# A change to a kernel

A Trainium2 kernel in Tile for eight cores. Each change is traced through the code before it is run; then its result is given, and at the end why.

## The inputs

From the reference program:

~~~python
D_MODEL = 2048
BATCH = 1
SEQ = 256
DEPTH = 1
HEAD_DIM = 128
N_HEADS_MOBA = 8
N_HEADS_DIL = 8
W_MOBA = N_HEADS_MOBA * HEAD_DIM
W_DIL = N_HEADS_DIL * HEAD_DIM
MOBA_BLOCK = 256
MOBA_TOPK = 3
MOBA_Q_CHUNK = 32
DIL_PATTERNS = ((128, 1), (512, 4), (2048, 16))
N_GROUPS = 4
EXPERTS_PER_GROUP = 8
N_EXPERTS = N_GROUPS * EXPERTS_PER_GROUP
EXPERT_TOPK = 2
D_EXPERT = D_MODEL // 4
MOE_BLOCK = 128
RMS_EPS = 1e-6
IN_COLS = 3 * W_MOBA + 3 * W_DIL + 2 * D_MODEL
kernel_name = "hybrid_moba_dilated_hmoe_block"
_drawn_inputs = setup_float32
def setup_float32(seed: int = 0) -> dict:
    key = jax.random.key(0)
    ks = jax.random.split(key, 16)
    D = D_MODEL
    L = DEPTH
    def nrm(k, shape, scale):
        return jax.random.normal(k, shape, jnp.float32) * scale
    return {
        "x": nrm(ks[0], (BATCH, SEQ, D), 1.0),
        "norm1_g": 1.0 + nrm(ks[1], (L, D), 0.02),
        "w_in": nrm(ks[2], (L, D, IN_COLS), D ** -0.5),
        "b_gates": nrm(ks[3], (L, 2 * D), 0.01),
        "w_out_moba": nrm(ks[4], (L, W_MOBA, D), W_MOBA ** -0.5),
        "w_out_dil": nrm(ks[5], (L, W_DIL, D), W_DIL ** -0.5),
        "w_o": nrm(ks[6], (L, D, D), D ** -0.5),
        "norm2_g": 1.0 + nrm(ks[7], (L, D), 0.02),
        "w_group": nrm(ks[8], (L, D, N_GROUPS), D ** -0.5),
        "b_group": nrm(ks[9], (L, N_GROUPS), 0.01),
        "w_expert": nrm(ks[10], (L, D, N_EXPERTS), D ** -0.5),
        "b_expert": nrm(ks[11], (L, N_EXPERTS), 0.01),
        "w_gate": nrm(ks[12], (L, N_EXPERTS, D, D_EXPERT), D ** -0.5),
        "w_up": nrm(ks[13], (L, N_EXPERTS, D, D_EXPERT), D ** -0.5),
        "w_down": nrm(ks[14], (L, N_EXPERTS, D_EXPERT, D), D_EXPERT ** -0.5),
        "norm_f_g": 1.0 + nrm(ks[15], (D,), 0.02),
    }
def setup_float32(seed=0):
    import zlib
    import numpy as np
    out = dict(_drawn_inputs(seed))
    spreads = {}
    factors = {'b_gates': 24.957,
     'b_group': 38.689,
     'b_expert': 13.622,
     'norm_f_g': 20.637,
     'norm1_g': 2.784,
     'norm2_g': 5.056}
    for name, (base, spread) in spreads.items():
        noise = np.random.default_rng([zlib.crc32(name.encode()), seed]).standard_normal(out[name].shape)
        drawn = base * np.exp(spread * noise) if base else spread * noise
        out[name] = __import__('jax').numpy.asarray(drawn.astype(out[name].dtype))
    for name, factor in factors.items():
        out[name] = (out[name] * factor).astype(out[name].dtype)
    return out
def setup_inputs():
    return {k: jnp.asarray(v).astype(jnp.bfloat16) for k, v in setup_float32(0).items()}
~~~

## The kernel

This version passes the check below.

~~~python
import numpy as np
import concourse.bass as bass
from concourse import mybir
F32, F16, BF = mybir.dt.float32, mybir.dt.float16, mybir.dt.bfloat16
ALU = mybir.AluOpType
ACT = mybir.ActivationFunctionType
AX = mybir.AxisListType
GROUPS = [list(range(8))]
NEG = -1.0e30
EPS = 1e-6
CAP = 64
DEPTH = 3
WARM_O = 10
WARM_T = 16
WARM_X = 34
def input_shard_spec():
    a = ("core_a", "core_b", "hbm")
    return {
        "w_out_moba": (None, None, a),
        "w_out_dil": (None, None, a),
        "w_o": (None, None, a),
        "w_group": (None, a, None),
        "w_expert": (None, a, None),
        "w_gate": (None, a, None, None),
        "w_up": (None, a, None, None),
        "w_down": (None, a, None, None),
    }
def _tables():
    p = np.arange(128)[:, None]
    k = np.arange(128)[None, :]
    per = np.zeros((8, 128, 320), np.float16)
    slope = np.zeros((8, 2), np.float32)
    s = 2.0 ** (-8.0 * np.arange(1, 17) / 16)
    sm, sd = s[0::2], s[1::2]
    for c in range(8):
        for blk, d in ((0, p - k), (1, p - k + 128)):
            if c < 4:
                cnt = (d >= 0) * 1
            else:
                cnt = (((d >= 0) & (d <= 128)) * 1 + ((d >= 0) & (d % 4 == 0)) + ((d >= 0) & (d % 16 == 0)))
            per[c, :, blk * 128:(blk + 1) * 128] = cnt
        for h in range(2):
            slope[c, h] = -(sm[2 * c + h] if c < 4 else sd[2 * (c - 4) + h])
        for i in range(2):
            for a in range(16):
                per[c, c * 16 + a, 256 + i * 32 + 2 * a + i] = 1.0
    com = np.zeros((128, 320), np.float16)
    com[:, 0:128] = ((p % 32) == (k % 32))
    com[:, 128:192] = np.where(np.arange(64) < CAP, np.arange(64), -5)[None, :]
    com[:, 192:256] = np.arange(64)[None, :]
    for i in range(2):
        for q in range(128):
            com[q, 256 + i * 32 + 2 * (q % 16) + i] = 1.0
    sel4 = np.zeros((4, 128), np.float16)
    for b in range(4):
        sel4[b, b * 32:(b + 1) * 32] = 1.0
    return per, slope, com, sel4
def kernel(tc, ins, outs):
    nc = tc.nc
    out = outs[0]
    per_np, slope_np, com_np, sel4_np = _tables()
    per_d = nc.inline_tensor(per_np, name="per_core_tab")
    slope_d = nc.inline_tensor(slope_np, name="slope_tab")
    sel4_d = nc.inline_tensor(sel4_np, name="sel4_tab")
    com_d = nc.inline_tensor(com_np, name="common_tab")
    pid = nc.sync.partition_id()
    vpid = nc.vector.partition_id()
    pool = tc.alloc_tile_pool(name="sb", bufs=1)
    wk = tc.alloc_tile_pool(name="wk", bufs=2)
    wp = tc.alloc_tile_pool(name="wp", bufs=14)
    pp = tc.alloc_tile_pool(name="pp", bufs=6, space=bass.MemoryType.PSUM)
    pz = tc.alloc_tile_pool(name="pz", bufs=1, space=bass.MemoryType.PSUM)
    scratch = pz.tile([128, 512], F32, name="scratch")
    def ps_tile(name="ps"):
        return pp.tile([128, 512], F32, name=name, tag="ps")
    def keep_warm(n):
        for _ in range(n):
            nc.tensor.matmul(scratch[:], lhsT=ones16[:], rhs=ones16[:].unsqueeze(1).to_broadcast([128, 4, 128]), start=True, stop=True)
    x_sb = pool.tile([128, 2, 2048], BF, name="x_sb", tag="T4")
    g1v = pool.tile([16, 128], BF, name="g1v")
    nc.sync.dma_start(out=x_sb[:, 0, :], in_=ins["x"][0, 0:128, :])
    nc.scalar.dma_start(out=g1v[:], in_=ins["norm1_g"][0].rearrange("(j p) -> j p", p=128))
    nc.sync.dma_start(out=x_sb[:, 1, :], in_=ins["x"][0, 128:256, :])
    dist = pool.tile([128, 2, 128], F32, name="dist", tag="b2")
    nc.gpsimd.iota(dist[:], pattern=[[128, 2], [-1, 128]], base=0, channel_multiplier=1, allow_small_or_imprecise_dtypes=True)
    tiny = pool.tile([128, 2], F32, name="tiny")
    nc.vector.memset(tiny[:], 0.0)
    nc.scalar.activation(tiny[:, 0:1], tiny[:, 1:2], ACT.Tanh)
    ones16 = pool.tile([128, 128], F16, name="ones16")
    nc.vector.memset(ones16[:], 1.0)
    com = pool.tile([128, 320], F16, name="com")
    BO16 = com[:, 0:128]
    iota64 = com[:, 128:192]
    iota_all = com[:, 192:256]
    vec = pool.tile([22, 128], BF, name="vec")
    perm_d = pool.tile([128, 4, 128], F32, name="perm_d", tag="b1")
    perm = pool.tile([128, 4, 128], BF, name="perm")
    per = pool.tile([128, 320], F16, name="per")
    slope = pool.tile([128, 2], F32, name="slope")
    sel4 = pool.tile([4, 128], F16, name="sel4")
    wrb = pool.tile([128, 2, 36], BF, name="wrb")
    rbv = pool.tile([1, 36], BF, name="rbv")
    gfv = pool.tile([4, 512], BF, name="gfv")
    small = [
        lambda: nc.sync.dma_start(out=per[:], in_=per_d[bass.ds(pid, 1), :, :].rearrange("o p n -> (o p) n")),
        lambda: nc.sync.dma_start(out=slope[:], in_=slope_d[bass.ds(pid, 1), :].rearrange("o n -> (o n)").partition_broadcast(128)),
        lambda: nc.sync.dma_start(out=vec[0:16, :], in_=ins["norm2_g"][0].rearrange("(j p) -> j p", p=128)),
        lambda: nc.sync.dma_start(out=vec[16:18, :], in_=ins["b_gates"][0, bass.ds(pid * 256, 256)].rearrange("(j p) -> j p", p=128)),
        lambda: nc.sync.dma_start(out=vec[18:20, :], in_=ins["b_gates"][0, bass.ds(pid * 256 + 2048, 256)].rearrange("(j p) -> j p", p=128)),
        lambda: nc.sync.dma_start(out=vec[20:22, :], in_=ins["norm2_g"][0, bass.ds(pid * 256, 256)].rearrange("(j p) -> j p", p=128)),
        lambda: nc.sync.dma_start(out=wrb[:, :, 0:4], in_=ins["w_group"][0].rearrange("(j p) n -> p j n", p=128)),
        lambda: nc.sync.dma_start(out=wrb[:, :, 4:36], in_=ins["w_expert"][0].rearrange("(j p) n -> p j n", p=128)),
        lambda: nc.sync.dma_start(out=rbv[:, 0:4], in_=ins["b_group"][0].partition_broadcast(1)),
        lambda: nc.sync.dma_start(out=rbv[:, 4:36], in_=ins["b_expert"][0].partition_broadcast(1)),
        lambda: nc.sync.dma_start(out=gfv[:], in_=ins["norm_f_g"].rearrange("(b n) -> b n", b=4)),
        lambda: nc.sync.dma_start(out=sel4[:], in_=sel4_d[:]),
        lambda: nc.sync.dma_start(out=com[:], in_=com_d[:]),
    ]
    stream = []
    def sdma(out, in_, depth=DEPTH):
        ins_ = nc.sync.dma_start(out=out, in_=in_)
        if len(stream) >= depth:
            tc.add_manual_dep(ins_.ins, stream[-depth].ins.name,
                              mybir.DependencyInfo(mybir.DependencyClass.Sync, mybir.DependencyReason.DATA),
                              reason="bound the queue that exchanges wait behind")
        stream.append(ins_)
        if small and len(stream) > 1:
            small.pop(0)()
        return ins_
    def wchunk(src, name, parts=2):
        t = wp.tile([128, 16, 256], BF, name=name, tag="w")
        n = 16 // parts
        for q in range(parts):
            sdma(t[:, q * n:(q + 1) * n, :], src[:, q * n:(q + 1) * n, :])
        return t
    def win(col):
        return ins["w_in"][0, :, bass.ds(col, 256)].rearrange("(j p) n -> p j n", p=128)
    qbase = (pid // 4) * 2048 + pid * 256
    wq = wchunk(win(qbase), "wq")
    wkk = wchunk(win(qbase + 1024), "wkk")
    wv = wchunk(win(qbase + 2048), "wv")
    wgm = wchunk(win(pid * 256 + 6144), "wgm")
    wgd = wchunk(win(pid * 256 + 8192), "wgd")
    wout = wp.tile([128, 16, 256], BF, name="wout", tag="w")
    sdma(wout[:, 0:8, :], ins["w_out_moba"][0].rearrange("(j p) n -> p j n", p=128))
    sdma(wout[:, 8:16, :], ins["w_out_dil"][0].rearrange("(j p) n -> p j n", p=128))
    wo = wchunk(ins["w_o"][0].rearrange("(j p) n -> p j n", p=128), "wo")
    def gate_up(e):
        g = ins["w_gate"][0, e].rearrange("(j p) n -> p j n", p=128)
        u = ins["w_up"][0, e].rearrange("(j p) n -> p j n", p=128)
        gs, us = [], []
        for q in range(2):
            gs.append(wchunk(g[:, :, q * 256:(q + 1) * 256], f"wg{e}{q}"))
            us.append(wchunk(u[:, :, q * 256:(q + 1) * 256], f"wu{e}{q}"))
        return gs, us
    def wdown(e):
        return ins["w_down"][0, e].rearrange("(j p) n -> p j n", p=128)
    wgu, wd = [], {}
    for e in range(4):
        wgu.append(gate_up(e))
        if e < 2:
            for q in range(2):
                t = wp.tile([128, 2, 4, 512], BF, name=f"wd{e}{q}", tag="w")
                for qq in range(2):
                    b = q * 2 + qq
                    sdma(t[:, qq], wdown(e)[:, :, b * 512:(b + 1) * 512])
                    wd[e, b] = t[:, qq]
    for b in range(4):
        t = wp.tile([128, 2, 4, 512], BF, name=f"wd23{b}", tag="w")
        for e in (2, 3):
            n = 2 if e == 3 and b == 3 else 1
            w = 512 // n
            for q in range(n):
                sdma(t[:, e - 2, :, q * w:(q + 1) * w], wdown(e)[:, :, b * 512 + q * w:b * 512 + (q + 1) * w], DEPTH if b < 3 else 3 + e + q)
            wd[e, b] = t[:, e - 2]
    ET = mybir.EngineType
    order = tc.manual_schedule(engines={ET.PE, ET.Pool, ET.DVE, ET.Activation})
    order.__enter__()
    idbf = pool.tile([128, 128], BF, name="idbf")
    nc.vector.tensor_scalar(idbf[:], dist[:, 0, :], 0.0, None, ALU.is_equal)
    id32 = pool.tile([128, 128], F32, name="id32")
    nc.gpsimd.tensor_copy(id32[:], idbf[:])
    id16 = pool.tile([128, 128], F16, name="id16")
    nc.gpsimd.tensor_copy(id16[:], idbf[:])
    id16 = id16[:]
    nc.gpsimd.iota(perm_d[:], pattern=[[-1, 2], [128, 2], [-2, 128]], base=0, channel_multiplier=1, allow_small_or_imprecise_dtypes=True)
    nc.gpsimd.tensor_scalar(perm[:], perm_d[:], 0.0, 2.0, ALU.is_equal, ALU.mult)
    ones32 = pool.tile([128, 128], F32, name="ones32")
    nc.gpsimd.memset(ones32[:], 1.0)
    mhalf = pool.tile([128, 2], F32, name="mhalf")
    nc.gpsimd.memset(mhalf[:], -0.5)
    keep_warm(5)
    nc.vector.tensor_copy(tiny[:, 0:1], dist[:, 0, bass.ds(vpid * 4, 1)])
    hT = pool.tile([128, 16, 256], F16, name="hT", tag="T1")
    g1T = pool.tile([128, 16], F32, name="g1T")
    pv = ps_tile()
    nc.tensor.transpose(pv[:].bitcast(BF)[:, 0:16], g1v[:], idbf[0:16, 0:16])
    nc.vector.tensor_copy(g1T[:], pv[:].bitcast(BF)[:, 0:16])
    ss = pool.tile([128, 2], F32, name="ss")
    junk = [pool.tile([128, 2048], BF, name=f"junk{i}", tag=f"ysb{i}") for i in range(2)]
    for i in range(2):
        for jb in range(2):
            ps = ps_tile()
            psb = ps[:].bitcast(BF).rearrange("p (j t) -> p j t", j=8)
            for jj in range(8):
                j = jb * 8 + jj
                nc.tensor.transpose(psb[:, jj, :], x_sb[:, i, j * 128:(j + 1) * 128], idbf[:])
            if (i, jb) != (0, 1):
                nc.vector.tensor_tensor(
                    hT[:, jb * 8:jb * 8 + 8, i * 128:(i + 1) * 128], psb,
                    g1T[:, jb * 8:jb * 8 + 8].unsqueeze(2).to_broadcast([128, 8, 128]), ALU.mult)
            else:
                for jj in range(8):
                    nc.scalar.activation(hT[:, 8 + jj, i * 128:(i + 1) * 128], psb[:, jj, :], ACT.Copy, scale=g1T[:, 8 + jj:9 + jj])
    nc.scalar.activation(junk[0][:], x_sb[:, 0, :], ACT.Square, accum_out=ss[:, 0:1])
    nc.vector.scalar_tensor_tensor(junk[1][:], x_sb[:, 1, :], 1.0, x_sb[:, 1, :], ALU.mult, ALU.mult, accum_out=ss[:, 1:2])
    rs = pool.tile([128, 2], F32, name="rs")
    nc.vector.tensor_scalar(rs[:], ss[:], 1.0 / 2048.0, EPS, ALU.mult, ALU.add)
    nc.gpsimd.tensor_tensor(rs[:], rs[:], mhalf[:], ALU.pow)
    logc = pool.tile([128, 256], F32, name="logc", tag="b7")
    lt = pool.tile([128, 256], F32, name="lt", tag="b6")
    nc.gpsimd.tensor_scalar(logc[:], per[:, 0:256], 1.5, float(np.log(2.0)), ALU.is_gt, ALU.mult)
    nc.gpsimd.tensor_scalar(lt[:], per[:, 0:256], 2.5, float(np.log(1.5)), ALU.is_gt, ALU.mult)
    nc.gpsimd.tensor_tensor(logc[:], logc[:], lt[:], ALU.add)
    nc.gpsimd.tensor_scalar(lt[:], per[:, 0:256], 0.5, NEG, ALU.is_lt, ALU.mult)
    nc.gpsimd.tensor_tensor(logc[:], logc[:], lt[:], ALU.add)
    U16 = pool.tile([128, 128], F16, name="U16")
    nc.gpsimd.tensor_scalar(U16[:], dist[:, 0, :], 0.0, None, ALU.is_lt)
    U16 = U16[:]
    def two(ps):
        return ps[:].rearrange("p (h t) -> p h t", h=2)
    def proj_half(ps, w, h):
        for j in range(16):
            nc.tensor.matmul(ps[:, h * 256:(h + 1) * 256], lhsT=w[:, j, h * 128:(h + 1) * 128], rhs=hT[:, j, :], start=j == 0, stop=j == 15)
    qT = pool.tile([128, 2, 256], F32, name="qT", tag="b3")
    kT = pool.tile([128, 2, 256], F32, name="kT", tag="b4")
    vt = pool.tile([128, 2, 256], F16, name="vt", tag="b5")
    psq, psk = ps_tile(), ps_tile()
    for h in range(2):
        proj_half(psq, wq, h)
    proj_half(psk, wkk, 0)
    psr = ps_tile()
    for i in range(2):
        d32 = wk.tile([128, 128], F32, name="d32", tag="ta")
        nc.vector.tensor_scalar(d32[:], id32[:], rs[:, i:i + 1], None, ALU.mult)
        nc.tensor.matmul(psr[:, i * 128:(i + 1) * 128], lhsT=ones32[:], rhs=d32[:], start=True, stop=True)
    R = pool.tile([128, 256], F32, name="R")
    nc.scalar.copy(R[:], psr[:, 0:256])
    Rb = R[:].unsqueeze(1).to_broadcast([128, 2, 256])
    nc.vector.tensor_tensor(qT[:], two(psq), Rb, ALU.mult)
    proj_half(psk, wkk, 1)
    for h in range(2):
        nc.vector.tensor_tensor(kT[:, h, :], psk[:, h * 256:(h + 1) * 256], R[:], ALU.mult)
    psv = ps_tile()
    def vhalf(i):
        for j in range(16):
            nc.tensor.matmul(psv[:, i * 256:(i + 1) * 256], lhsT=hT[:, j, i * 128:(i + 1) * 128], rhs=wv[:, j, :], start=j == 0, stop=j == 15)
        nc.scalar.activation(vt[:, i, :], psv[:, i * 256:(i + 1) * 256], ACT.Copy, scale=rs[:, i:i + 1])
    pv = ps_tile()
    pvb = pv[:].bitcast(BF)
    nc.tensor.transpose(pvb[:, 0:22], vec[:], idbf[0:22, 0:22])
    vT = pool.tile([128, 22], F32, name="vT")
    nc.scalar.copy(vT[:], pvb[:, 0:22])
    hbg = pool.tile([128, 4], F32, name="hbg")
    nc.gpsimd.tensor_scalar(hbg[:], vT[:, 16:20], 0.5, None, ALU.mult)
    bias = pool.tile([128, 2, 3, 128], F32, name="bias", tag="b1")
    for h in range(2):
        nc.vector.scalar_tensor_tensor(bias[:, h, 1:3, :], dist[:], slope[:, h:h + 1],
                                       logc[:].rearrange("p (b k) -> p b k", b=2), ALU.mult, ALU.add)
        nc.gpsimd.tensor_copy(bias[:, h, 0, :], bias[:, h, 1, :])
    SC = 128.0 ** -0.5
    vhalf(0)
    mine_o = pool.tile([128, 2, 256], F16, name="mine_o")
    pT, p16s = [], []
    for h in range(2):
        ps = ps_tile()
        nc.tensor.matmul(ps[:, 0:128], lhsT=qT[:, h, 0:128], rhs=kT[:, h, 0:128], start=True, stop=True)
        nc.tensor.matmul(ps[:, 128:256], lhsT=qT[:, h, 128:256], rhs=kT[:, h, 128:256], start=True, stop=True)
        nc.tensor.matmul(ps[:, 256:384], lhsT=qT[:, h, 128:256], rhs=kT[:, h, 0:128], start=True, stop=True)
        s_sb = wk.tile([128, 384], F32, name="s_sb")
        nc.vector.scalar_tensor_tensor(s_sb[:], ps[:, 0:384], SC, bias[:, h].rearrange("p b k -> p (b k)"), ALU.mult, ALU.add)
        nm = wk.tile([128, 3], F32, name="nm")
        nc.vector.tensor_reduce(nm[:, 0:1], s_sb[:, 0:128], AX.X, ALU.max, negate=True)
        nc.vector.tensor_reduce(nm[:, 1:2], s_sb[:, 128:384], AX.X, ALU.max, negate=True)
        l = wk.tile([128, 2], F32, name="l")
        pe = wk.tile([128, 384], F32, name="pe")
        nc.scalar.activation(pe[:, 0:128], s_sb[:, 0:128], ACT.Exp, bias=nm[:, 0:1], accum_out=l[:, 0:1])
        nc.scalar.activation(pe[:, 128:384], s_sb[:, 128:384], ACT.Exp, bias=nm[:, 1:2], accum_out=l[:, 1:2])
        p16s.append((pe, l))
    vhalf(1)
    psg = [ps_tile(), None]
    proj_half(psg[0], wgm, 0)
    for h in range(2):
        pe, l = p16s[h]
        rl = wk.tile([128, 2], F32, name="rl")
        nc.vector.reciprocal(rl[:], l[:])
        p16 = wk.tile([128, 384], F16, name="p16")
        nc.vector.tensor_scalar(p16[:, 0:128], pe[:, 0:128], rl[:, 0:1], None, ALU.mult)
        nc.vector.tensor_scalar(p16[:, 128:384], pe[:, 128:384], rl[:, 1:2], None, ALU.mult)
        pst = ps_tile()
        pst16 = pst[:].bitcast(F16)
        for b in range(3):
            nc.tensor.transpose(pst16[:, b * 128:(b + 1) * 128], p16[:, b * 128:(b + 1) * 128], id16)
        t = wk.tile([128, 384], F16, name="pT")
        if h == 0:
            nc.scalar.copy(t[:], pst16[:, 0:384])
        else:
            nc.vector.tensor_copy(t[:], pst16[:, 0:384])
        pT.append(t)
    for h in range(2):
        pso = ps_tile()
        hs = slice(h * 128, (h + 1) * 128)
        nc.tensor.matmul(pso[:, 0:128], lhsT=vt[:, 0, hs], rhs=pT[h][:, 0:128], start=True, stop=True)
        nc.tensor.matmul(pso[:, 128:256], lhsT=vt[:, 1, hs], rhs=pT[h][:, 128:256], start=True, stop=False)
        nc.tensor.matmul(pso[:, 128:256], lhsT=vt[:, 0, hs], rhs=pT[h][:, 256:384], start=False, stop=True)
        if h == 0:
            nc.scalar.copy(mine_o[:, h, :], pso[:, 0:256])
        else:
            nc.vector.tensor_copy(mine_o[:, h, :], pso[:, 0:256])
    gates = []
    def gate(gi):
        gt = pool.tile([128, 2, 256], F32, name=f"gate{gi}", tag=f"b{6 + gi}")
        for jj in range(2):
            nc.vector.tensor_tensor(gt[:, jj, :], psg[gi][:, jj * 256:(jj + 1) * 256], R[:], ALU.mult)
            nc.scalar.activation(gt[:, jj, :], gt[:, jj, :], ACT.Tanh, scale=0.5, bias=hbg[:, gi * 2 + jj:gi * 2 + jj + 1])
        gates.append(gt)
    all_o = pool.tile([128, 8, 512], F16, name="all_o", tag="T2")
    with tc.collective(replica_groups=GROUPS, shared_outs=[all_o[:]], sems=1) as cc:
        (sem,) = cc.sems
        cc.remote_dma_broadcast_einops(all_o[:], mine_o[:].rearrange("p h t -> p (h t)"), remote_sem=sem, repeat="R p f -> S p R f")
        cc.wait_inc(sem, 16, acquire=[all_o[:]])
    proj_half(psg[0], wgm, 1)
    psg[1] = ps_tile()
    for h in range(2):
        proj_half(psg[1], wgd, h)
    gate(0)
    gate(1)
    psb = ps_tile()
    nc.tensor.matmul(psb[:], lhsT=sel4[:], rhs=gfv[:], start=True, stop=True)
    gf = pool.tile([128, 512], BF, name="gf")
    nc.scalar.copy(gf[:], psb[:])
    psb = ps_tile()
    nc.tensor.matmul(psb[:, 0:36], lhsT=ones16[0:1, :], rhs=rbv[:], start=True, stop=True)
    rb = pool.tile([128, 36], F32, name="rb")
    nc.scalar.copy(rb[:], psb[:, 0:36])
    keep_warm(WARM_O)
    mine_t = pool.tile([128, 2, 256], F16, name="mine_t")
    for jj in range(2):
        psy = ps_tile()
        for gi in range(2):
            for hh in range(8):
                r, h = gi * 4 + hh // 2, hh % 2
                nc.tensor.matmul(psy[:, gi * 256:(gi + 1) * 256], lhsT=wout[:, gi * 8 + hh, jj * 128:(jj + 1) * 128], rhs=all_o[:, r, h * 256:(h + 1) * 256], start=hh == 0, stop=hh == 7)
        ta = wk.tile([128, 256], F32, name="ta", tag="ta")
        tb = wk.tile([128, 256], F32, name="tb", tag="tb")
        nc.vector.scalar_tensor_tensor(ta[:], gates[0][:, jj, :], 1.0, psy[:, 0:256], ALU.add, ALU.mult)
        nc.vector.scalar_tensor_tensor(tb[:], gates[1][:, jj, :], 1.0, psy[:, 256:512], ALU.add, ALU.mult)
        nc.vector.tensor_tensor(mine_t[:, jj, :], ta[:], tb[:], ALU.add)
    all_t = pool.tile([128, 8, 512], F16, name="all_t", tag="T3")
    with tc.collective(replica_groups=GROUPS, shared_outs=[all_t[:]], sems=1) as cc:
        (sem,) = cc.sems
        cc.remote_dma_broadcast_einops(all_t[:], mine_t[:].rearrange("p h t -> p (h t)"), remote_sem=sem, repeat="R p f -> S p R f")
        cc.wait_inc(sem, 16, acquire=[all_t[:]])
    all_t5 = all_t[:].rearrange("p r (j t i) -> p r j t i", j=2, i=2)
    ppid = nc.tensor.partition_id()
    psxs = [ps_tile(), ps_tile()]
    for i in range(2):
        for blk in range(2):
            nc.tensor.matmul(psxs[i][:, 0:256], lhsT=perm[:, i * 2 + blk, :], rhs=x_sb[:, blk, bass.ds(ppid * 256, 256)], start=blk == 0, stop=False)
    keep_warm(WARM_T)
    wr32 = pool.tile([128, 2, 36], F32, name="wr32")
    nc.gpsimd.tensor_tensor(wr32[:], wrb[:], vT[:, 20:22].unsqueeze(2).to_broadcast([128, 2, 36]), ALU.mult)
    I32 = mybir.dt.int32
    mine_x = pool.tile([128, 2, 256], F16, name="mine_x")
    mine_l = pool.tile([128, 2, 40], I32, name="mine_l")
    nc.gpsimd.memset(mine_l[:].bitcast(F32), 0.0)
    all_x = pool.tile([128, 2, 8, 256], F16, name="all_x")
    all_l = pool.tile([128, 8, 80], I32, name="all_l")
    x1 = pool.tile([128, 2, 256], F32, name="x1", tag="b2")
    x1T = pool.tile([128, 2, 256], F32, name="x1T", tag="b1")
    extra = pool.tile([128, 2, 2048], F16, name="extra", tag="T4")
    with tc.collective(replica_groups=GROUPS, shared_outs=[all_x[:], all_l[:]], sems=3) as cc:
        for i in range(2):
            psx = psxs[i]
            for r in range(8):
                for jj in range(2):
                    nc.tensor.matmul(psx[:, 0:256], lhsT=all_t5[:, r, jj, :, i], rhs=wo[:, r * 2 + jj, :], start=False, stop=r * 2 + jj == 15)
            nc.vector.tensor_scalar(x1[:, i, :], psx[:, 0:256], 0.5, None, ALU.mult)
            sp = mine_l[:, i, :].bitcast(F32)
            junk2 = wk.tile([128, 256], F32, name="junk2", tag="ta")
            nc.scalar.activation(junk2[:], x1[:, i, :], ACT.Square, accum_out=sp[:, 36:37])
            nc.scalar.copy(mine_x[:, i, :], x1[:, i, :])
            if i == 0:
                cc.remote_dma_broadcast_einops(all_x[:, 0], mine_x[:, 0, :], remote_sem=cc.sems[0], repeat="R p f -> S p R f")
        for i in range(2):
            pst = ps_tile()
            for jj in range(2):
                nc.tensor.transpose(pst[:, jj * 128:(jj + 1) * 128], x1[:, i, jj * 128:(jj + 1) * 128], id32[:])
            nc.vector.tensor_copy(x1T[:, :, i * 128:(i + 1) * 128], pst[:, 0:256].rearrange("p (j t) -> p j t", j=2))
            psl = ps_tile()
            for jj in range(2):
                nc.tensor.matmul(psl[:, 0:36], lhsT=x1T[:, jj, i * 128:(i + 1) * 128], rhs=wr32[:, jj, :], start=jj == 0, stop=jj == 1)
            nc.vector.tensor_copy(mine_l[:, i, :].bitcast(F32)[:, 0:36], psl[:, 0:36])
        cc.remote_dma_broadcast_einops(all_l[:], mine_l[:].rearrange("p i t -> p (i t)"), remote_sem=cc.sems[1], repeat="R p f -> S p R f")
        cc.remote_dma_broadcast_einops(all_x[:, 1], mine_x[:, 1, :], remote_sem=cc.sems[2], repeat="R p f -> S p R f")
        cc.wait_inc(cc.sems[1], 16, acquire=[all_l[:]])
        cc.wait_inc(cc.sems[0], 16, acquire=[all_x[:, 0]])
        cc.wait_inc(cc.sems[2], 16, acquire=[all_x[:, 1]])
    keep_warm(WARM_X)
    lg = pool.tile([128, 2, 37], F32, name="lg")
    for i in range(2):
        nc.vector.tensor_reduce(lg[:, i, :], all_l[:, :, i * 40:i * 40 + 40].bitcast(F32)[:, :, 0:37].rearrange("p r c -> p c r"), AX.X, ALU.add)
    rstd = pool.tile([128, 2], F32, name="rstd")
    nc.vector.tensor_scalar(rstd[:], lg[:, :, 36], 1.0 / 2048.0, EPS, ALU.mult, ALU.add)
    nc.gpsimd.tensor_tensor(rstd[:], rstd[:], mhalf[:], ALU.pow)
    L = pool.tile([128, 2, 36], F32, name="L")
    for i in range(2):
        nc.vector.scalar_tensor_tensor(L[:, i, :], lg[:, i, 0:36], rstd[:, i:i + 1], rb[:], ALU.mult, ALU.add)
    g_max = pool.tile([128, 2], F32, name="g_max")
    nc.vector.tensor_reduce(g_max[:], L[:, :, 0:4], AX.X, ALU.max)
    gd = pool.tile([128, 2, 4], F32, name="gd")
    nc.vector.tensor_tensor(gd[:], L[:, :, 0:4], g_max[:].unsqueeze(2).to_broadcast([128, 2, 4]), ALU.subtract)
    pen = pool.tile([128, 2, 4], F32, name="pen")
    nc.vector.tensor_scalar(pen[:], gd[:], 0.0, NEG, ALU.is_lt, ALU.mult)
    ml = pool.tile([128, 2, 32], F32, name="ml")
    nc.vector.tensor_tensor(ml[:].rearrange("p i (g e) -> p i g e", g=4), L[:, :, 4:36].rearrange("p i (g e) -> p i g e", g=4),
                            pen[:].unsqueeze(3).to_broadcast([128, 2, 4, 8]), ALU.add)
    top = pool.tile([128, 2, 8], F32, name="top")
    for i in range(2):
        nc.vector.max(top[:, i, :], ml[:, i, :])
    mloc = pool.tile([128, 2, 4], F16, name="mloc")
    nc.vector.tensor_tensor(mloc[:], ml[:, :, bass.ds(vpid * 4, 4)], top[:, :, 1:2].to_broadcast([128, 2, 4]), ALU.is_ge)
    md = pool.tile([128, 2, 32], F32, name="md")
    nc.vector.tensor_tensor(md[:], ml[:], top[:, :, 0:1].to_broadcast([128, 2, 32]), ALU.subtract)
    mask = pool.tile([128, 2, 32], F32, name="mask")
    nc.vector.tensor_tensor(mask[:], ml[:], top[:, :, 1:2].to_broadcast([128, 2, 32]), ALU.is_ge)
    psp = ps_tile()
    nc.tensor.matmul(psp[:, 0:4], lhsT=U16, rhs=mloc[:, 0, :], start=True, stop=True)
    nc.tensor.matmul(psp[:, 4:8], lhsT=ones16[:], rhs=mloc[:, 0, :], start=True, stop=False)
    nc.tensor.matmul(psp[:, 4:8], lhsT=U16, rhs=mloc[:, 1, :], start=False, stop=True)
    for i in range(2):
        nc.tensor.matmul(psp[:, 8:12], lhsT=ones16[:], rhs=mloc[:, i, :], start=i == 0, stop=i == 1)
    keep_warm(4)
    posm = pool.tile([128, 8], F32, name="posm")
    nc.vector.scalar_tensor_tensor(posm[:], psp[:, 0:8], 1000.0, mloc[:].rearrange("p i e -> p (i e)"), ALU.add, ALU.mult)
    posf = pool.tile([128, 8], F16, name="posf")
    nc.vector.tensor_scalar(posf[:], posm[:], -1000.0, None, ALU.add)
    S01 = pool.tile([128, 8, 64], F16, name="S01", tag="b4")
    nc.vector.tensor_tensor(S01[:], iota64.unsqueeze(1).to_broadcast([128, 8, 64]), posf[:].unsqueeze(2).to_broadcast([128, 8, 64]), ALU.is_equal)
    Sr = pool.tile([128, 2, 256], F16, name="Sr", tag="b3")
    for i in range(2):
        nc.vector.tensor_scalar(Sr[:, i, :], S01[:, i * 4:(i + 1) * 4, :].rearrange("p e s -> p (e s)"), rstd[:, i:i + 1], None, ALU.mult)
    hg = pool.tile([128, 16, 256], F16, name="hg", tag="T1")
    for jp in range(8):
        ps = ps_tile()
        for jj in range(2):
            for i in range(2):
                nc.tensor.matmul(ps[:, jj * 256:(jj + 1) * 256], lhsT=all_x[:, i, jp, jj * 128:(jj + 1) * 128], rhs=Sr[:, i, :], start=i == 0, stop=i == 1)
        if jp % 2 == 0:
            nc.vector.tensor_tensor(hg[:, jp * 2:jp * 2 + 2, :], ps[:].rearrange("p (j t) -> p j t", j=2),
                                    vT[:, jp * 2:2 + jp * 2].unsqueeze(2).to_broadcast([128, 2, 256]), ALU.mult)
        else:
            for jj in range(2):
                j = jp * 2 + jj
                nc.scalar.activation(hg[:, j, :], ps[:, jj * 256:(jj + 1) * 256], ACT.Copy, scale=vT[:, j:1 + j])
    most = pool.tile([128, 1], I32, name="most")
    nc.vector.tensor_reduce(most[:], psp[:, 8:12], AX.X, ALU.max)
    ge = pool.tile([128, 2, 4], F32, name="ge")
    nc.scalar.activation(ge[:], gd[:], ACT.Exp)
    me = pool.tile([128, 2, 32], F32, name="me")
    nc.scalar.activation(me[:], md[:], ACT.Exp)
    nc.vector.tensor_tensor(me[:], me[:], mask[:], ALU.mult)
    den = pool.tile([128, 2, 2], F32, name="den")
    nc.vector.tensor_reduce(den[:, :, 0], me[:], AX.X, ALU.add)
    nc.vector.tensor_reduce(den[:, :, 1], ge[:], AX.X, ALU.add)
    wsc = pool.tile([128, 2], F32, name="wsc")
    nc.vector.scalar_tensor_tensor(wsc[:], den[:, :, 0], 2.0, den[:, :, 1], ALU.mult, ALU.mult)
    nc.vector.reciprocal(wsc[:], wsc[:])
    wloc = pool.tile([128, 2, 4], F32, name="wloc")
    nc.vector.tensor_tensor(wloc[:], me[:, :, bass.ds(vpid * 4, 4)], wsc[:].unsqueeze(2).to_broadcast([128, 2, 4]), ALU.mult)
    Sw = pool.tile([128, 8, 64], F16, name="Sw", tag="b5")
    nc.vector.tensor_tensor(Sw[:], S01[:], wloc[:].rearrange("p i e -> p (i e)").unsqueeze(2).to_broadcast([128, 8, 64]), ALU.mult)
    SwT = pool.tile([128, 2, 2, 128], F16, name="SwT")
    ysb = [pool.tile([128, 2048], F16, name=f"ysb{pr}", tag=f"ysb{pr}") for pr in range(2)]
    def expert_up(e, warm=0):
        gs, us = wgu[e]
        act = wk.tile([128, 4, 64], F16, name="act")
        ps = ps_tile()
        for q in range(2):
            for wi, w in enumerate((gs[q], us[q])):
                for mm in range(2):
                    c = wi * 256 + (q * 2 + mm) * 64
                    for j in range(16):
                        nc.tensor.matmul(ps[:, c:c + 64], lhsT=w[:, j, mm * 128:(mm + 1) * 128], rhs=hg[:, j, e * 64:(e + 1) * 64], start=j == 0, stop=j == 15)
                keep_warm(warm)
        ex = wk.tile([128, 256], F32, name="ex", tag="tb")
        nc.scalar.activation(ex[:], ps[:, 0:256], ACT.Tanh, scale=0.5)
        nc.vector.scalar_tensor_tensor(ex[:], ex[:], 1.0, ps[:, 0:256], ALU.add, ALU.mult)
        nc.vector.tensor_tensor(act[:].rearrange("p m s -> p (m s)"), ex[:], ps[:, 256:512], ALU.mult)
        return act
    def expert_down(e, act, b, lo=0, hi=512):
        w = wd[e, b]
        po = (e % 2) * 64
        mid = (lo + hi) // 2
        ps = ps_tile()
        for m in range(4):
            nc.tensor.matmul(ps[po:po + 64, lo:hi], lhsT=act[:, m, :], rhs=w[:, m, lo:hi], start=m == 0, stop=m == 3)
        dst = ysb[e // 2][po:po + 64, b * 512:(b + 1) * 512]
        nc.vector.tensor_copy(dst[:, lo:mid], ps[po:po + 64, lo:mid])
        nc.scalar.copy(dst[:, mid:hi], ps[po:po + 64, mid:hi])
    nc.gpsimd.memset(extra[:], 0.0)
    bo32 = pool.tile([128, 128], F32, name="bo32")
    nc.gpsimd.tensor_copy(bo32[:], BO16)
    acts = [expert_up(0)]
    pst = ps_tile()
    pst16 = pst[:].bitcast(F16)
    for pr in range(2):
        for i in range(2):
            nc.tensor.transpose(pst16[:, (pr * 2 + i) * 128:(pr * 2 + i + 1) * 128], Sw[:, i * 4 + pr * 2:i * 4 + pr * 2 + 2, :].rearrange("p e s -> p (e s)"), id16)
    nc.vector.tensor_copy(SwT[:].rearrange("p a b t -> p (a b t)"), pst16[:, 0:512])
    acts.append(expert_up(1))
    ET = mybir.EngineType
    tc.mark_branch_hint_location("ov", "LikelyTaken", engines=(ET.PE, ET.Activation, ET.DVE, ET.Pool))
    for e in range(2):
        for b in range(4):
            expert_down(e, acts[e], b)
    ov_w = pool.tile([128, 16, 256], BF, name="ov_w", tag="T2")
    ov_h = pool.tile([128, 20, 192], F16, name="ov_h", tag="T3")
    ov_s = pool.tile([128, 3, 2, 192], F16, name="ov_s", tag="b1")
    ov_t = pool.tile([128, 2, 256], F16, name="ov_t", tag="b2")
    ov_y = pool.tile([128, 2, 512], F16, name="ov_y", tag="b6")
    ov_e = pool.tile([128, 384], F32, name="ov_e", tag="b7")
    ov_p = pool.tile([128, 3, 8], F32, name="ov_p")
    ET = mybir.EngineType
    full = nc.values_load(most[0:1, 0:1], engines=(ET.PE, ET.Activation, ET.DVE, ET.Pool), min_val=0, max_val=256)
    with tc.If(full > CAP, preferred_fallthrough_block=True, label="ov"):
        for k in range(3):
            nc.vector.tensor_scalar(ov_p[:, k, :], posf[:], -float(CAP + 64 * k), None, ALU.add)
        for e in range(4):
            for i in range(2):
                c = i * 4 + e
                for k in range(3):
                    nc.vector.tensor_scalar(ov_s[:, 0, i, k * 64:(k + 1) * 64], iota_all, ov_p[:, k, c:c + 1], None, ALU.is_equal)
                nc.vector.tensor_scalar(ov_s[:, 1, i, :], ov_s[:, 0, i, :], rstd[:, i:i + 1], None, ALU.mult)
                nc.vector.tensor_scalar(ov_s[:, 2, i, :], ov_s[:, 0, i, :], wloc[:, i, e:e + 1], None, ALU.mult)
            for j in range(16):
                ps = ps_tile()
                for i in range(2):
                    nc.tensor.matmul(ps[:, 0:192], lhsT=all_x[:, i, j // 2, (j % 2) * 128:(j % 2 + 1) * 128], rhs=ov_s[:, 1, i, :], start=i == 0, stop=i == 1)
                nc.vector.tensor_scalar(ov_h[:, j, :], ps[:, 0:192], vT[:, j:j + 1], None, ALU.mult)
            pst = ps_tile()
            pst16 = pst[:].bitcast(F16)
            for hh in range(2):
                for i in range(2):
                    nc.tensor.transpose(pst16[0:96, hh * 256 + i * 128:hh * 256 + (i + 1) * 128], ov_s[:, 2, i, hh * 96:(hh + 1) * 96], id16)
            nc.vector.tensor_copy(ov_t[0:96].rearrange("p h t -> p (h t)"), pst16[0:96, 0:512])
            for q in range(2):
                gu = []
                for w in ("w_gate", "w_up"):
                    nc.gpsimd.dma_start(out=ov_w[:], in_=ins[w][0, e].rearrange("(j p) n -> p j n", p=128)[:, :, q * 256:(q + 1) * 256])
                    ps = ps_tile()
                    for mm in range(2):
                        for j in range(16):
                            nc.tensor.matmul(ps[:, mm * 192:(mm + 1) * 192], lhsT=ov_w[:, j, mm * 128:(mm + 1) * 128], rhs=ov_h[:, j, :], start=j == 0, stop=j == 15)
                    gu.append(ps)
                nc.scalar.activation(ov_e[:], gu[0][:, 0:384], ACT.Tanh, scale=0.5)
                nc.vector.scalar_tensor_tensor(ov_e[:], ov_e[:], 1.0, gu[0][:, 0:384], ALU.add, ALU.mult)
                nc.vector.tensor_tensor(ov_h[:, 16 + q * 2:18 + q * 2, :].rearrange("p m s -> p (m s)"), ov_e[:], gu[1][:, 0:384], ALU.mult)
            for b in range(4):
                wst = ov_w[:].rearrange("p j n -> p (j n)")[:, 0:2048].rearrange("p (m n) -> p m n", m=4)
                nc.gpsimd.dma_start(out=wst, in_=wdown(e)[:, :, b * 512:(b + 1) * 512])
                for hh in range(2):
                    ps = ps_tile()
                    for m in range(4):
                        nc.tensor.matmul(ps[0:96, :], lhsT=ov_h[:, 16 + m, hh * 96:(hh + 1) * 96], rhs=wst[:, m, :], start=m == 0, stop=m == 3)
                    nc.vector.tensor_copy(ov_y[0:96, hh, :], ps[0:96, :])
                for i in range(2):
                    ps = ps_tile()
                    for hh in range(2):
                        nc.tensor.matmul(ps[:], lhsT=ov_t[0:96, hh, i * 128:(i + 1) * 128], rhs=ov_y[0:96, hh, :], start=hh == 0, stop=hh == 1)
                    ex_b = extra[:, i, b * 512:(b + 1) * 512]
                    nc.vector.tensor_tensor(ex_b, ps[:], ex_b, ALU.add)
    zf = pz.tile([128, 512], F32, name="zf")
    sel16 = per[:, 256:320].rearrange("p (i m) -> p i m", i=2)
    pre = pool.tile([128, 2, 2048], F16, name="pre", tag="T2")
    for b in range(4):
        bs = slice(b * 512, (b + 1) * 512)
        for i in range(2):
            ps = ps_tile()
            nc.tensor.matmul(ps[:], lhsT=id16, rhs=extra[:, i, bs], start=True, stop=False)
            nc.tensor.matmul(ps[:], lhsT=SwT[:, 0, i, :], rhs=ysb[0][:, bs], start=False, stop=True)
            if i == 0:
                nc.vector.tensor_copy(pre[:, i, bs], ps[:])
            else:
                nc.scalar.copy(pre[:, i, bs], ps[:])
    pieces = [(0, 0, 512), (1, 0, 512), (2, 0, 512), (3, 0, 256), (3, 256, 512)]
    def residual(z, b, h):
        for i in range(2):
            nc.tensor.matmul(z[b * 32:(b + 1) * 32, h * 256:(h + 1) * 256], lhsT=sel16[:, i, :], rhs=all_x[:, i, 2 * b + h, :], start=i == 0, stop=False)
    for b in range(4):
        residual(zf, b, 0)
    acts.append(expert_up(2))
    acts.append(expert_up(3, 2))
    eps_t = pool.tile([128, 1], F32, name="eps_t")
    nc.vector.memset(eps_t[:], EPS)
    root = pool.tile([128, 1], I32, name="root")
    nc.scalar.activation(root[:].bitcast(F32), acts[3][:, 0, 0:1], ACT.Sqrt, scale=0.0, bias=eps_t[:])
    zl = scratch
    for b in range(4):
        residual(zl, b, 1)
    Y = pool.tile([128, 2, 2048], BF, name="Y", tag="T1")
    Zall = pool.tile([128, 2, 2048], BF, name="Zall", tag="T3")
    Fall = pool.tile([128, 8, 512], BF, name="Fall", tag="T4")
    Sall = pool.tile([128, 8, 1], I32, name="Sall")
    zg = pool.tile([128, 512], BF, name="zg")
    fs = pool.tile([128, 2], F32, name="fs")
    pieces = [(0, 0, 512), (1, 0, 512), (2, 0, 512), (3, 0, 256), (3, 256, 512)]
    with tc.collective(replica_groups=GROUPS, shared_outs=[Zall[:], Fall[:], Sall[:]], sems=9) as cc:
        comb = {}
        part = {}
        def down(k, e):
            b, lo, hi = pieces[k]
            if e == 2:
                part[k] = ps_tile()
                if k >= 3:
                    comb[k] = ps_tile()
                    nc.tensor.matmul(comb[k][:, lo:hi], lhsT=id16, rhs=pre[:, 1, b * 512 + lo:b * 512 + hi], start=True, stop=False)
            po = (e % 2) * 64
            for m in range(4):
                nc.tensor.matmul(part[k][po:po + 64, lo:hi], lhsT=acts[e][:, m, :], rhs=wd[e, b][:, m, lo:hi], start=m == 0, stop=m == 3)
            if e == 3:
                nc.scalar.copy(ysb[1][:, b * 512 + lo:b * 512 + hi], part[k][:, lo:hi])
        def combine(k):
            b, lo, hi = pieces[k]
            bs = slice(b * 512 + lo, b * 512 + hi)
            for i in (1, 0):
                folded = i == 1 and k >= 3
                ps = comb[k] if folded else ps_tile()
                nc.tensor.matmul(ps[:, lo:hi], lhsT=SwT[:, 1, i, :], rhs=ysb[1][:, bs], start=not folded, stop=True)
                if folded:
                    nc.scalar.copy(Y[:, i, bs], ps[:, lo:hi])
                else:
                    nc.vector.tensor_tensor(Y[:, i, bs], ps[:, lo:hi], pre[:, i, bs], ALU.add)
        spans = [(0, 1024), (1024, 1536), (1536, 1792), (1792, 2048)]
        def exchange(k):
            bs = slice(*spans[k])
            cc.remote_dma_broadcast_einops(Zall[:, :, bs], Y[:, :, bs], remote_sem=cc.sems[k], rearrange="R (S a) i n -> S (R a) i n", sizes=dict(a=16))
        def arrived(k):
            cc.wait_inc(cc.sems[k], 16, acquire=[Zall[:, :, slice(*spans[k])]])
        bank = (zf, zl)
        def absorb(b, h):
            z = bank[h]
            cs = slice(h * 256, (h + 1) * 256)
            for i in range(2):
                nc.tensor.matmul(z[b * 32:(b + 1) * 32, cs], lhsT=com[:, 256 + i * 32:288 + i * 32], rhs=Zall[:, i, b * 512 + h * 256:b * 512 + (h + 1) * 256], start=False, stop=i == 1)
        def quarter(g, h):
            return bank[h][g * 64:(g + 1) * 64, h * 256:(h + 1) * 256], slice(g * 64, (g + 1) * 64), slice(h * 256, (h + 1) * 256)
        junkf = pool.tile([128, 512], F32, name="junkf", tag="b6")
        def square(g, h):
            z, rows, cols = quarter(g, h)
            nc.scalar.activation(junkf[rows, cols], z, ACT.Square, accum_out=fs[rows, h:h + 1])
        def scale(g, h):
            z, rows, cols = quarter(g, h)
            nc.vector.tensor_tensor(zg[rows, cols], z, gf[rows, cols], ALU.mult)
        def send_sums(g, h):
            _, rows, cols = quarter(g, h)
            cc.remote_dma_broadcast_einops(Fall[rows, :, cols], zg[rows, cols], remote_sem=cc.sems[4 + 2 * g + h], repeat="R p f -> S p R f")
        for k in range(2):
            down(k, 2)
            down(k, 3)
            combine(k)
        exchange(0)
        down(2, 2)
        down(2, 3)
        down(3, 2)
        down(4, 2)
        combine(2)
        exchange(1)
        down(3, 3)
        down(4, 3)
        combine(3)
        exchange(2)
        combine(4)
        exchange(3)
        arrived(0)
        for h in range(2):
            absorb(0, h)
            absorb(1, h)
        for h in range(2):
            scale(0, h)
            square(0, h)
            send_sums(0, h)
        arrived(1)
        arrived(2)
        absorb(2, 0)
        absorb(3, 0)
        scale(1, 0)
        square(1, 0)
        send_sums(1, 0)
        arrived(3)
        absorb(2, 1)
        absorb(3, 1)
        scale(1, 1)
        square(1, 1)
        send_sums(1, 1)
        psf = ps_tile()
        for h in range(2):
            nc.tensor.matmul(psf[:, 0:1], lhsT=bo32[:], rhs=fs[:, h:h + 1], start=h == 0, stop=h == 1)
        nc.scalar.activation(root[:].bitcast(F32), psf[:, 0:1], ACT.Sqrt, scale=1.0 / 2048.0, bias=eps_t[:])
        cc.remote_dma_broadcast_einops(Sall[:], root[:], remote_sem=cc.sems[8], repeat="R p f -> S p R f")
        for g in range(2):
            for h in range(2):
                cc.wait_inc(cc.sems[4 + 2 * g + h], 16, acquire=[Fall[g * 64:(g + 1) * 64, :, h * 256:(h + 1) * 256]])
        cc.wait_inc(cc.sems[8], 16, acquire=[Sall[:]])
    order.__exit__(None, None, None)
    ov = out[0].rearrange("(r m) (b n) -> b m r n", r=8, b=4)
    Sv = pool.tile([128, 8], F32, name="Sv")
    nc.vector.reciprocal(Sv[:], Sall[:].rearrange("p r o -> p (r o)").bitcast(F32))
    for r in range(8):
        if r % 4 == 3:
            nc.scalar.activation(Fall[:, r, :], Fall[:, r, :], ACT.Copy, scale=Sv[:, r:r + 1])
        else:
            nc.vector.tensor_scalar(Fall[:, r, :], Fall[:, r, :], Sv[:, r:r + 1], None, ALU.mult)
    nc.sync.dma_start(out=out[0, 0:32, :].rearrange("m (b n) -> b m n", b=4), in_=Fall[:, 0, :])
    for b, lo, hi in ((0, 1, 4), (1, 1, 4), (2, 1, 8), (3, 1, 8), (0, 4, 8), (1, 4, 8)):
        nc.sync.dma_start(out=ov[b, :, lo:hi], in_=Fall[b * 32:(b + 1) * 32, lo:hi, :])
    for p_ in (pz, pp, wp, wk, pool):
        p_.release()
~~~

## The check

Each version is built for the chip and then run in the instruction-level simulator with its race detector on. The run must end, and the outputs must be finite and agree with the reference within bounds. A version can fail by a data race, a semaphore race, a deadlock, NaN or inf, wrong values, a read of memory that it has not written, or a refusal by the build. The simulator fills memory that was never written with NaN and refuses most reads of bytes that still belong to an earlier tile. Tile gives a tile its slot at its first write; tiles of one tag take their slots in the order in which the code first writes them, while other ready work may be reordered; a deadlock over slots is found when the kernel is built.

## Change 1, to the kernel above

~~~diff
--- before.py
+++ after.py
@@ -28,7 +28,7 @@
 def _tables():
     p = np.arange(128)[:, None]
     k = np.arange(128)[None, :]
-    per = np.zeros((8, 128, 320), np.float16)
+    per = np.zeros((8, 128, 256), np.float16)
     slope = np.zeros((8, 2), np.float32)
     s = 2.0 ** (-8.0 * np.arange(1, 17) / 16)
     sm, sd = s[0::2], s[1::2]
@@ -41,28 +41,17 @@
             per[c, :, blk * 128:(blk + 1) * 128] = cnt
         for h in range(2):
             slope[c, h] = -(sm[2 * c + h] if c < 4 else sd[2 * (c - 4) + h])
-        for i in range(2):
-            for a in range(16):
-                per[c, c * 16 + a, 256 + i * 32 + 2 * a + i] = 1.0
-    com = np.zeros((128, 320), np.float16)
-    com[:, 0:128] = ((p % 32) == (k % 32))
-    com[:, 128:192] = np.where(np.arange(64) < CAP, np.arange(64), -5)[None, :]
-    com[:, 192:256] = np.arange(64)[None, :]
-    for i in range(2):
-        for q in range(128):
-            com[q, 256 + i * 32 + 2 * (q % 16) + i] = 1.0
     sel4 = np.zeros((4, 128), np.float16)
     for b in range(4):
         sel4[b, b * 32:(b + 1) * 32] = 1.0
-    return per, slope, com, sel4
+    return per, slope, sel4
 def kernel(tc, ins, outs):
     nc = tc.nc
     out = outs[0]
-    per_np, slope_np, com_np, sel4_np = _tables()
+    per_np, slope_np, sel4_np = _tables()
     per_d = nc.inline_tensor(per_np, name="per_core_tab")
     slope_d = nc.inline_tensor(slope_np, name="slope_tab")
     sel4_d = nc.inline_tensor(sel4_np, name="sel4_tab")
-    com_d = nc.inline_tensor(com_np, name="common_tab")
     pid = nc.sync.partition_id()
     vpid = nc.vector.partition_id()
     pool = tc.alloc_tile_pool(name="sb", bufs=1)
@@ -88,14 +77,12 @@
     nc.scalar.activation(tiny[:, 0:1], tiny[:, 1:2], ACT.Tanh)
     ones16 = pool.tile([128, 128], F16, name="ones16")
     nc.vector.memset(ones16[:], 1.0)
-    com = pool.tile([128, 320], F16, name="com")
-    BO16 = com[:, 0:128]
-    iota64 = com[:, 128:192]
-    iota_all = com[:, 192:256]
+    iotas = pool.tile([128, 2, 64], F16, name="iotas")
+    iota64, iota_all = iotas[:, 0, :], iotas[:, 1, :]
     vec = pool.tile([22, 128], BF, name="vec")
     perm_d = pool.tile([128, 4, 128], F32, name="perm_d", tag="b1")
     perm = pool.tile([128, 4, 128], BF, name="perm")
-    per = pool.tile([128, 320], F16, name="per")
+    per = pool.tile([128, 256], F16, name="per")
     slope = pool.tile([128, 2], F32, name="slope")
     sel4 = pool.tile([4, 128], F16, name="sel4")
     wrb = pool.tile([128, 2, 36], BF, name="wrb")
@@ -114,7 +101,6 @@
         lambda: nc.sync.dma_start(out=rbv[:, 4:36], in_=ins["b_expert"][0].partition_broadcast(1)),
         lambda: nc.sync.dma_start(out=gfv[:], in_=ins["norm_f_g"].rearrange("(b n) -> b n", b=4)),
         lambda: nc.sync.dma_start(out=sel4[:], in_=sel4_d[:]),
-        lambda: nc.sync.dma_start(out=com[:], in_=com_d[:]),
     ]
     stream = []
     def sdma(out, in_, depth=DEPTH):
@@ -183,6 +169,8 @@
     id16 = pool.tile([128, 128], F16, name="id16")
     nc.gpsimd.tensor_copy(id16[:], idbf[:])
     id16 = id16[:]
+    iota_f = pool.tile([128, 64], F32, name="iota_f")
+    nc.gpsimd.iota(iota_f[:], pattern=[[1, 64]], base=0, channel_multiplier=0, allow_small_or_imprecise_dtypes=True)
     nc.gpsimd.iota(perm_d[:], pattern=[[-1, 2], [128, 2], [-2, 128]], base=0, channel_multiplier=1, allow_small_or_imprecise_dtypes=True)
     nc.gpsimd.tensor_scalar(perm[:], perm_d[:], 0.0, 2.0, ALU.is_equal, ALU.mult)
     ones32 = pool.tile([128, 128], F32, name="ones32")
@@ -344,6 +332,21 @@
     rb = pool.tile([128, 36], F32, name="rb")
     nc.scalar.copy(rb[:], psb[:, 0:36])
     keep_warm(WARM_O)
+    nc.gpsimd.tensor_copy(iotas[:], iota_f[:].unsqueeze(1).to_broadcast([128, 2, 64]))
+    if CAP < 64:
+        nc.gpsimd.memset(iotas[:, 0, CAP:64], -5.0)
+    folds = pool.tile([128, 2, 32], F16, name="folds")
+    sel16 = pool.tile([128, 2, 32], F16, name="sel16")
+    nc.gpsimd.memset(folds[:], 0.0)
+    nc.gpsimd.memset(sel16[:], 0.0)
+    red = pool.tile([128, 48], F32, name="red")
+    nc.vector.tensor_reduce(red[:, 0:16], id32[:].rearrange("p (k a) -> p a k", a=16), AX.X, ALU.add)
+    nc.vector.tensor_reduce(red[:, 16:48], id32[:].rearrange("p (k a) -> p a k", a=32), AX.X, ALU.add)
+    for i in range(2):
+        nc.vector.tensor_copy(folds[:].rearrange("p i (a t) -> p i a t", t=2)[:, i, :, i], red[:, 0:16])
+        nc.vector.tensor_copy(sel16[:].rearrange("p i (a t) -> p i a t", t=2)[:, i, :, i], id32[:, bass.ds(vpid * 16, 16)])
+    bo32 = pool.tile([128, 128], F32, name="bo32")
+    nc.vector.tensor_copy(bo32[:].rearrange("p (k a) -> p k a", k=4), red[:, 16:48].unsqueeze(1).to_broadcast([128, 4, 32]))
     mine_t = pool.tile([128, 2, 256], F16, name="mine_t")
     for jj in range(2):
         psy = ps_tile()
@@ -509,8 +512,6 @@
         nc.vector.tensor_copy(dst[:, lo:mid], ps[po:po + 64, lo:mid])
         nc.scalar.copy(dst[:, mid:hi], ps[po:po + 64, mid:hi])
     nc.gpsimd.memset(extra[:], 0.0)
-    bo32 = pool.tile([128, 128], F32, name="bo32")
-    nc.gpsimd.tensor_copy(bo32[:], BO16)
     acts = [expert_up(0)]
     pst = ps_tile()
     pst16 = pst[:].bitcast(F16)
@@ -581,7 +582,6 @@
                     ex_b = extra[:, i, b * 512:(b + 1) * 512]
                     nc.vector.tensor_tensor(ex_b, ps[:], ex_b, ALU.add)
     zf = pz.tile([128, 512], F32, name="zf")
-    sel16 = per[:, 256:320].rearrange("p (i m) -> p i m", i=2)
     pre = pool.tile([128, 2, 2048], F16, name="pre", tag="T2")
     for b in range(4):
         bs = slice(b * 512, (b + 1) * 512)
@@ -652,7 +652,7 @@
             z = bank[h]
             cs = slice(h * 256, (h + 1) * 256)
             for i in range(2):
-                nc.tensor.matmul(z[b * 32:(b + 1) * 32, cs], lhsT=com[:, 256 + i * 32:288 + i * 32], rhs=Zall[:, i, b * 512 + h * 256:b * 512 + (h + 1) * 256], start=False, stop=i == 1)
+                nc.tensor.matmul(z[b * 32:(b + 1) * 32, cs], lhsT=folds[:, i, :], rhs=Zall[:, i, b * 512 + h * 256:b * 512 + (h + 1) * 256], start=False, stop=i == 1)
         def quarter(g, h):
             return bank[h][g * 64:(g + 1) * 64, h * 256:(h + 1) * 256], slice(g * 64, (g + 1) * 64), slice(h * 256, (h + 1) * 256)
         junkf = pool.tile([128, 512], F32, name="junkf", tag="b6")
~~~

### Trace

1. The hunks, in order.
- `_tables`: `per` goes from 320 to 256 columns, and its selector columns and all of `com` go away.
- `kernel` head: `com_np` and `com_d` go.
- Tiles: `com` goes; `iotas` [128,2,64] F16 comes, with `iota64` and `iota_all` as its halves; `per` becomes [128,256].
- `small`: the last entry, the `com` load, goes; 12 remain.
- Setup: new `iota_f` [128,64] F32 and a Pool iota.
- After `keep_warm(WARM_O)`: a Pool copy into `iotas`; `folds`, `sel16`, `red` and `bo32` built on Pool and DVE.
- Old `bo32` tile and Pool copy go; the old `sel16` view of `per` goes.
- `absorb`: `lhsT=folds[:, i, :]`. No semaphore or PSUM bank changes.

2. `per`. The load takes `per_d[bass.ds(pid, 1), :, :]` as [128,256] into [128,256]. Remaining readers are the `per[:, 0:256]` lines for `logc` and `lt`. The only reader of columns 256 and up was the removed view. Shapes agree.

3. `small`. `sdma` pops one entry per call from the second call on. Five `wchunk` calls with two parts give 10 calls, `wout` gives 2, `wo` 2, and the experts many more, so all 12 entries are issued. The order of the first 12 is unchanged. The readers of the `com` load now depend on the new writers.

4. `iota_f`. The pattern `[[1, 64]]` with `channel_multiplier=0` gives 0..63 on each partition, in F32 as `dist` is. The copy broadcasts it to [128,2,64]; F16 holds 0..63 exactly. With `CAP = 64` the memset is skipped, and the old table was `arange(64)` in both halves. Does a reader come before the copy? First reads are `S01` (`iota64`) and the `ov` block (`iota_all`), both later in the text. The copy is a Pool instruction and `S01` a DVE one, so Tile's tracked dependency sets the wait. The Pool-to-Pool dependency iota_f to copy is also tracked, and each core reads only partitions that it wrote.

5. `red`. The view `"p (k a) -> p a k"` with a=16 has k=8, so `red[p, a]` is the sum over k of `id32[p, 16k+a]`. For p=0 only a=0 gives 1; p=37 gives a=5; p=127 gives a=15. That is p%16. With a=32, k=4: p=37 gives a=5, p=127 gives a=31. Output shapes [128,16] and [128,32] match slices 0:16 and 16:48, the reduction is over the innermost axis, and the output is F32. `id32` was written by Pool far earlier and is in its own slot, still needed by the later x1 transposes, so nothing has taken its bytes.

6. `folds`. The view splits 32 into a=16, t=2, index 2a+t. For i=0, `[:, 0, :, 0]` fills even columns; for i=1, odd ones. Old value: 1 at `2*(q%16)+i`. For q=37, i=1: column 11; new: a=5, t=1, column 11. The other columns are zero from the Pool memset, which precedes the copies by a tracked write-after-write. Matmul operand types are as before: F16 stationary, BF moving `Zall`.

7. `sel16`. The source `id32[:, bass.ds(vpid * 16, 16)]` for core 0 covers columns 0..15, for core 3 48..63, for core 7 112..127; the end is 128, in bounds. For core 3, partition 50, i=1: a=2, column 5; old table: row 3*16+2, column 2*2+1=5. `vpid` was read from the vector engine, and the copies run there, so the register belongs to the right engine.

8. `bo32`. The broadcast puts `red[p, 16+a]` at column 32k+a, so entry (p, c) is 1 where p%32 == c%32. For p=37, columns 5, 37, 69, 101. That is the old `BO16` table. It is read at the `psf` matmul, much later.

9. Engine legality. The additions touch SBUF only, so Pool meets no PSUM operand. No new DVE instruction has two tensor inputs, and each starts at partition 0, so the Trainium skill's vector-engine page on inputs from different quadrants does not apply.

10. Could the new DVE copies close a cycle? They wait on Pool memsets, and those follow Pool work whose inputs precede the first exchange's completion. If issuing the collective puts a wait on Pool, what meets it on the peers depends on nothing after this point. The next sends need `mine_t`, later in DVE order; `keep_warm` and PE work need none of the new tiles here. No edge leads back.

11. Space. Is there room? SBUF page of the Trainium skill: 224 KiB less 16 KiB, about 208 KiB, 212,992 bytes. Tiles are padded to 32 bytes. The old version:
- `wp` 14*8192 = 114,688; T1 to T4 32,768; ysb 8,192; b1 to b7 3072+2048*3+1024+2048*2 = 14,336 less 0. Running: 169,984 (3072+6144+1024+4096 = 14,336).
- `all_x` 8,192, `all_l` 2,560, mine_o/t/x 3,072, `mine_l` 320: 184,128.
- Early tiles: g1v 256, tiny 32, ones16 256, com 640, vec 256, perm 1024, per 640, slope 32, sel4 256, wrb 160, rbv 96, gfv 1024 = 4,672: 188,800.
- idbf 256, id32 512, id16 256, ones32 512, mhalf 32, g1T 64, ss 32, rs 32, U16 256, R 1024, vT 96, hbg 32 = 3,104: 191,904.
- Router and tail: gf, zg, SwT 3,072; bo32 512; rb 160, wr32 288, lg 320, L 288; ml, md, mask, me 1,024; top 64, ov_p 96; 17 tiles of 32 = 544: 6,368 in all: 198,272.
- `wk` 7,264 per buffer (ta, tb 2,048; s_sb, pe 3,072; p16, pT 1,536; act 512; three of 32), twice 14,528: 212,800.

12. The change removes 640 + 128 = 768 and adds iotas 256, iota_f 256, folds 128, sel16 128, red 192 = 960. Growth is 192 bytes, total 212,992: exactly 208 KiB. It fits by this count with nothing over. The page's figure is an approximation, and any further bytes that the builder reserves for itself are not printed, so a refusal stays possible but is not shown.

13. Weighing. The values of all five replaced tables agree entry by entry, every reader has a tracked earlier writer, and bounds hold at core 7. The riskiest access is the dynamic slice of `id32` into `sel16`, closed by `bass.ds(vpid * 16, 16)` ending at 128. The remaining doubt is the exact space fit. The forecast is a pass, with a refusal for space as the alternative.

Verdict before the run: it passes the check (chance of passing: 75 in 100).

### Result

The version was refused by the build.

~~~text
ValueError: Not enough space for pool "wp" with 112 kb per partition, max_allocated=0 in MemoryType.SB. There was 111.84375 kb per partition left
Pool allocated at kernel.py:67
~~~

## Trying a fix

The message says that pool `wp` needs 112 KiB per partition (14 slots of 16*256*2 = 8,192 bytes) and that 111.84375 KiB was left: 160 bytes short. The change gives back 768 bytes (`com` 640, `per` 128) and adds 960: `iotas` 256, `iota_f` 256, `folds` 128, `sel16` 128, `red` 192. The growth of 192 exceeds the 32 bytes that the passing version must have had spare. Step 12 counted that growth, but its total missed 160 bytes. A repair has to free at least 160. `red`, a tile of its own, lives only from its two reductions to the `folds` and `bo32` copies. Tag `b5` (1,024 bytes) is idle then: `vt` is last read by the `pso` matmuls, and `Sw` comes much later. Putting `red` there changes one line and frees 192.

~~~diff
--- before.py
+++ after.py
@@ -340,5 +340,5 @@
     nc.gpsimd.memset(folds[:], 0.0)
     nc.gpsimd.memset(sel16[:], 0.0)
-    red = pool.tile([128, 48], F32, name="red")
+    red = pool.tile([128, 48], F32, name="red", tag="b5")
     nc.vector.tensor_reduce(red[:, 0:16], id32[:].rearrange("p (k a) -> p a k", a=16), AX.X, ALU.add)
     nc.vector.tensor_reduce(red[:, 16:48], id32[:].rearrange("p (k a) -> p a k", a=32), AX.X, ALU.add)
~~~

Freeing 192 bytes leaves 112.03125 KiB for `wp`, 32 bytes more than it needs, and `b5` does not grow. First writes on the tag run `vt`, `red`, `Sw`. `red` waits for the `pso` matmuls, which precede it and depend on nothing later; `Sw` waits for DVE copies already issued, so no slot cycle arises. The remaining risk is a second fault in the new strided views that the refusal hid; their shapes and values agree with the old tables. Chance of passing: 90 in 100.

The patched version passed the check.

The run confirms that freeing 192 bytes lets the build finish and that no later fault shows; the patched version was not run on a chip. It cures the fault and gives up nothing, since DVE's earlier waits already cover both waits on `b5`. "its total missed 160 bytes" does not stand: a recount of step 11 finds no tile left out, so the 160 bytes lie in the room, which step 12 took from the page's approximate figure. Only 32 bytes stay spare; `iota_f`, read by one copy, still holds 256.

## Why change 1 failed

The rule that all SBUF pools open at the same time must fit the partition together is read from the message, which weighs the unchanged `wp` against what `sb` and `wk` left. An untagged tile with a name of its own in a pool with `bufs=1` adds its own padded bytes to `sb` for the whole kernel, however short its use.

By step 11's count `sb` and `wk` take 83,776 + 14,528 = 98,304 bytes in the failing version. Adding the 114,528 bytes that were left puts the budget at 212,832, not 212,992. By the same count the earlier kernel needed 212,800, so its margin of 32 bytes was all that protected these lines. With `red` in the slot of `vt` and `Sw` the need is 212,800 again. This is a limit on space alone: the values and the waits are not involved. The patch cures the fault for the check.

On a chip. The build refuses this version, so no program exists and nothing reaches a chip.

The trace in hindsight. Step 12 went wrong. Its growth of 192 is right, and a recount of step 11 gives the same 212,800 bytes. The error was in setting 212,992 against "exactly 208 KiB" and concluding "It fits by this count with nothing over".

The Trainium skill's SBUF page gives the room only as ≈208 KiB, so a sum landing on the last byte showed no fit. The firmer figure was in the passing kernel: 212,800 was known to build, and the next 192 bytes were not. The diff showed two short-lived tiles without a shared tag, `iota_f` and `red`.

The trace did name a refusal for space as the alternative, yet ranked it below a pass. Its value checks of `red`, `folds`, `sel16` and `bo32` stand: the patched version computes all four as before and passed.

To carry over. When a change adds tiles to a kernel whose SBUF sum is already near the limit, add every new slot and every growth of a shared one in padded bytes, and subtract what the change removes. Treat the page's ≈208 KiB as approximate: net growth with no margin shown makes a refusal likely.
